# A change to a kernel

A Trainium2 kernel in Tile for eight cores. Each change is traced through the code before it is run; then its result is given, and at the end why.

## The inputs

From the reference program:

~~~python
D_MODEL = 1024
BATCH = 1
SEQ = 1024
DEPTH = 2
N_MIXERS = 2
GRID_W = 64
Q_BLOCK = 128
EPS = 1e-6
A_HEAD_DIM = 64
A_N_HEADS = D_MODEL // (2 * A_HEAD_DIM)
A_ROT = A_HEAD_DIM // 4
ROPE_THETA_1D = 500000.0
B_HEAD_DIM = 128
B_N_HEADS = D_MODEL // B_HEAD_DIM
B_N_KV = max(1, B_N_HEADS // 4)
B_GROUP = B_N_HEADS // B_N_KV
ROPE_THETA_AXIAL = 10000.0
D_FF = -(-8 * D_MODEL // (3 * 256)) * 256
N_A_LAYERS = (DEPTH + 1) // 2
N_B_LAYERS = DEPTH // 2
kernel_name = "hybrid_diffattn_axialgqa_adaln_encoder"
_drawn_inputs = setup_float32
def setup_float32(seed: int = 0) -> dict:
    key = jax.random.key(0)
    ks = jax.random.split(key, 24)
    f32 = jnp.float32
    D = D_MODEL
    nrm = lambda k, shape, s: jax.random.normal(k, shape, f32) * s
    b_qkv_out = B_N_HEADS * B_HEAD_DIM + 2 * B_N_KV * B_HEAD_DIM
    return {
        "x": nrm(ks[0], (BATCH, SEQ, D), 1.0),
        "c": nrm(ks[1], (BATCH, D), 1.0),
        "ada_w": nrm(ks[2], (DEPTH, D, 6 * D), 0.5 * D ** -0.5),
        "ada_b": nrm(ks[3], (DEPTH, 6 * D), 0.01),
        "norm1_g": 1.0 + nrm(ks[4], (DEPTH, D), 0.02),
        "norm2_g": 1.0 + nrm(ks[5], (DEPTH, D), 0.02),
        "a_w_qkv": nrm(ks[6], (N_A_LAYERS, D, 3 * D), D ** -0.5),
        "a_w_o": nrm(ks[7], (N_A_LAYERS, D, D), D ** -0.5),
        "a_lam_q1": nrm(ks[8], (N_A_LAYERS, A_HEAD_DIM), 0.1),
        "a_lam_k1": nrm(ks[9], (N_A_LAYERS, A_HEAD_DIM), 0.1),
        "a_lam_q2": nrm(ks[10], (N_A_LAYERS, A_HEAD_DIM), 0.1),
        "a_lam_k2": nrm(ks[11], (N_A_LAYERS, A_HEAD_DIM), 0.1),
        "a_subln_g": 1.0 + nrm(ks[12], (N_A_LAYERS, 2 * A_HEAD_DIM), 0.02),
        "b_w_qkv": nrm(ks[13], (N_B_LAYERS, D, b_qkv_out), D ** -0.5),
        "b_w_o": nrm(ks[14], (N_B_LAYERS, B_N_HEADS * B_HEAD_DIM, D), (B_N_HEADS * B_HEAD_DIM) ** -0.5),
        "b_qnorm_g": 1.0 + nrm(ks[15], (N_B_LAYERS, B_HEAD_DIM), 0.02),
        "b_knorm_g": 1.0 + nrm(ks[16], (N_B_LAYERS, B_HEAD_DIM), 0.02),
        "f_w_in": nrm(ks[17], (DEPTH, D, 2 * D_FF), D ** -0.5),
        "f_w_out": nrm(ks[18], (DEPTH, D_FF, D), D_FF ** -0.5),
        "final_g": 1.0 + nrm(ks[19], (D,), 0.02),
    }
def setup_float32(seed=0):
    import zlib
    import numpy as np
    out = dict(_drawn_inputs(seed))
    spreads = {}
    factors = {'ada_b': 3.309,
     'norm1_g': 8.0,
     'norm2_g': 6.912,
     'a_lam_q1': 6.535,
     'a_lam_k1': 8.0,
     'a_lam_q2': 64.0,
     'a_subln_g': 8.0,
     'b_qnorm_g': 8.0,
     'b_knorm_g': 8.0,
     'final_g': 8.307,
     'a_lam_k2': 8.0}
    for name, (base, spread) in spreads.items():
        noise = np.random.default_rng([zlib.crc32(name.encode()), seed]).standard_normal(out[name].shape)
        drawn = base * np.exp(spread * noise) if base else spread * noise
        out[name] = __import__('jax').numpy.asarray(drawn.astype(out[name].dtype))
    for name, factor in factors.items():
        out[name] = (out[name] * factor).astype(out[name].dtype)
    return out
def setup_inputs():
    return {k: jnp.asarray(v).astype(jnp.bfloat16) for k, v in setup_float32(0).items()}
~~~

## The kernel

This version passes the check below.

~~~python
import math
import ml_dtypes
import numpy as np
from concourse import bass, mybir
from concourse.kernels.custom_comms.mesh import (
    tile_mesh_allgather_device,
    tile_mesh_alltoall_device,
)
GROUPS = [list(range(8))]
S = 1024
D = 1024
P = 128
NT = 8
FF = 2816
EPS = 1e-6
LAM_INIT = [0.8 - 0.6 * math.exp(-0.3 * i) for i in range(2)]
F32 = mybir.dt.float32
F16 = mybir.dt.float16
BF16 = mybir.dt.bfloat16
F32R = mybir.dt.float32r
ENG = mybir.EngineType
ALU = mybir.AluOpType
ACTF = mybir.ActivationFunctionType
AX = mybir.AxisListType
RING = 11
def input_shard_spec():
    return {}
def _tables():
    t = np.arange(S)
    half = 8
    fr = 500000.0 ** (-np.arange(half, dtype=np.float32) / half)
    ang = t[:, None].astype(np.float32) * fr[None].astype(np.float32)
    c, s = np.cos(ang), np.sin(ang)
    ra = np.stack([np.concatenate([c, c], 1), np.concatenate([-s, s], 1)], 1)
    ra = ra.reshape(NT, P, 2, 16).transpose(1, 2, 0, 3).reshape(P, 2 * NT * 16)
    half = 32
    fr = 10000.0 ** (-np.arange(half, dtype=np.float32) / half)
    ar = (t // 64)[:, None].astype(np.float32) * fr[None].astype(np.float32)
    ac = (t % 64)[:, None].astype(np.float32) * fr[None].astype(np.float32)
    cb = np.concatenate([np.cos(ar), np.cos(ar), np.cos(ac), np.cos(ac)], 1)
    sb = np.concatenate([-np.sin(ar), np.sin(ar), -np.sin(ac), np.sin(ac)], 1)
    rb = np.concatenate([cb, sb], 1)
    return ra.astype(np.float32), rb.astype(np.float32)
def kernel(tc, ins, outs):
    nc = tc.nc
    out = outs[0]
    ra_np, rb_np = _tables()
    ra_d = nc.inline_tensor(ra_np, name="rope_a")
    rb_d = nc.inline_tensor(rb_np, name="rope_b")
    idh_d = nc.inline_tensor(np.eye(P, dtype=np.float16), name="ident_h")
    idb_d = nc.inline_tensor(np.eye(P).astype(ml_dtypes.bfloat16), name="ident_b")
    pid_s = nc.sync.partition_id()
    pid_a = nc.scalar.partition_id()
    V, A, G, T = nc.vector, nc.scalar, nc.gpsimd, nc.tensor
    import contextlib
    es = contextlib.ExitStack()
    with es:
        cst = es.enter_context(tc.sbuf_pool(name="cst", bufs=1))
        wring = es.enter_context(tc.sbuf_pool(name="wring", bufs=RING))
        psum = es.enter_context(tc.psum_pool(name="psum", bufs=1))
        def psA(name):
            return psum.tile([P, 1024], F32, name=name, tag="A", bufs=3)
        def psB(name, dt=F32, n=None):
            n = n or (512 if dt == F32 else 1024)
            return psum.tile([P, n], dt, name=name, tag="B", bufs=2)
        def after(a, b):
            tc.add_manual_dep(a.ins, b.ins.name, mybir.DependencyInfo(mybir.DependencyClass.Sync, mybir.DependencyReason.DATA), reason="order")
        def ordered():
            return tc.manual_schedule(engines={ENG.PE, ENG.DVE, ENG.Activation})
        gate_ins = [None]
        items = []
        def add_item(name, parts):
            items.append((name, parts))
        def wo_items(nm, w):
            for h in range(2):
                add_item(
                    f"{nm}{h}",
                    [
                        (
                            2 * q * 1024,
                            2 * 1024,
                            w[0][(h * 4 + 2 * q) * P : (h * 4 + 2 * q + 2) * P, :].rearrange("(k p) n -> p k n", p=P),
                        )
                        for q in range(2)
                    ],
                )
        def ffn_items(l):
            wi, w2 = ins["f_w_in"][l], ins["f_w_out"][l]
            def o_item(j):
                add_item(
                    f"f{l}_o{j}",
                    [
                        (2 * q * 1024, 2048, w2[j * 512 + q * 256 : j * 512 + (q + 1) * 256, :].rearrange("(k p) n -> p k n", p=P))
                        for q in range(2 if j < 5 else 1)
                    ],
                )
            for j in range(6):
                if j < 5:
                    for gu in range(2):
                        c0 = gu * FF + j * 512
                        add_item(
                            f"f{l}_{'gu'[gu]}{j}",
                            [
                                (4 * q * 512, 4 * 512, wi[q * 512 : (q + 1) * 512, c0 : c0 + 512].rearrange("(k p) n -> p k n", p=P))
                                for q in range(2)
                            ],
                        )
                else:
                    add_item(
                        f"f{l}_gu{j}",
                        [
                            (gu * 2048, 2048, wi[:, gu * FF + j * 512 : gu * FF + j * 512 + 256].rearrange("(k p) n -> p k n", p=P))
                            for gu in range(2)
                        ],
                    )
                if j:
                    o_item(j - 1)
            o_item(5)
        adw = ins["ada_w"]
        add_item("adar", [(0, 4096, adw[0][:, bass.ds(pid_s * 512 + 2048, 512)].rearrange("(k p) n -> p k n", p=P))])
        for h in range(2):
            add_item(f"ada1{h}", [(0, 3072, adw[1][:, bass.ds(pid_s * 768 + h * 384, 384)].rearrange("(k p) n -> p k n", p=P))])
        wo_items("woA", ins["a_w_o"])
        ffn_items(0)
        for c in (0, 1, 2):
            add_item(
                f"wb{c}",
                [
                    (4 * q * 512, 2048, ins["b_w_qkv"][0][q * 512 : (q + 1) * 512, c * 512 : (c + 1) * 512].rearrange("(k p) n -> p k n", p=P))
                    for q in range(2)
                ],
            )
        wo_items("woB", ins["b_w_o"])
        ffn_items(1)
        ring = {}
        nxt = [0]
        def prefetch(upto):
            while nxt[0] < min(upto, len(items)):
                name, parts = items[nxt[0]]
                t = wring.tile([P, 4096], BF16, name=name, tag="w")
                for off, ln, src in parts:
                    n = src.shape[2]
                    dma = nc.sync.dma_start(out=t[:, off : off + ln].rearrange("p (k n) -> p k n", n=n), in_=src)
                    if gate_ins[0] is not None:
                        after(dma, gate_ins[0])
                ring[name] = t
                nxt[0] += 1
        used = [0]
        def take(name):
            assert items[used[0]][0] == name, (items[used[0]][0], name)
            prefetch(used[0] + 1)
            used[0] += 1
            return ring[name]
        def ahead():
            prefetch(used[0] + RING)
        idh = cst.tile([P, P], F16, name="idh")
        idb = cst.tile([P, P], BF16, name="idb")
        idr = cst.tile([P, P], F32R, name="idr")
        vec = cst.tile([P, P], BF16, name="vec")
        cvec = cst.tile([16, P], BF16, name="cvec")
        wsrc = cst.tile([P, 512], F16, name="wsrc")
        V.memset(wsrc[:], 1.0)
        ones_h = cst.tile([P, P], F16, name="ones_h")
        rope_a = cst.tile([P, 2, NT, 16], F32, name="rope_a_s")
        rope_b = cst.tile([P, 2, P], F32, name="rope_b_s")
        lamv = cst.tile([P, 4, 64], BF16, name="lamv")
        gqk = cst.tile([P, 2, P], BF16, name="gqk")
        fin_g = cst.tile([P, D], BF16, name="fin_g")
        x_own = cst.tile([P, D], BF16, name="x_own")
        xres = cst.tile([P, D], F32, name="xres")
        mod0 = cst.tile([P, 48], F32, name="mod0")
        mod1 = cst.tile([P, 48], F32, name="mod1")
        vT = cst.tile([P, P], F32, name="vT")
        nhalf = cst.tile([P, 16], F32, name="nhalf")
        warm = cst.tile([P, 2], F32, name="warm")
        V.memset(ones_h[:], 1.0)
        V.memset(nhalf[:], -0.5)
        V.memset(warm[:], 0.0)
        A.dma_start(out=cvec[0:8, :], in_=ins["c"][0].rearrange("(k n) -> k n", n=P))
        A.dma_start(out=cvec[8:9, :], in_=ins["a_subln_g"][:, :])
        A.dma_start(out=idb[:], in_=idb_d[:, :])
        A.dma_start(out=vec[0:96, :], in_=ins["ada_b"][:, :].rearrange("l (b n) -> (l b) n", n=P))
        A.dma_start(out=vec[96:112, :], in_=ins["norm1_g"][:, :].rearrange("l (b n) -> (l b) n", n=P))
        A.dma_start(out=vec[112:128, :], in_=ins["norm2_g"][:, :].rearrange("l (b n) -> (l b) n", n=P))
        att = es.enter_context(contextlib.ExitStack())
        apool = att.enter_context(tc.sbuf_pool(name="apool", bufs=1))
        qk = apool.tile([P, NT, 256], F32R, name="qk")
        vv = apool.tile([P, NT, P], F16, name="vv")
        qT = apool.tile([P, S], F32R, name="qT")
        kT = apool.tile([P, S], F32R, name="kT")
        p1 = contextlib.ExitStack()
        xp = p1.enter_context(tc.sbuf_pool(name="xp", bufs=1))
        ada_u = xp.tile([P, 8, 256], BF16, name="ada_u")
        nc.sync.dma_start(out=ada_u[:], in_=adw[0][:, bass.ds(pid_s * 256, 256)].rearrange("(k p) n -> p k n", p=P))
        nc.sync.dma_start(out=x_own[:], in_=ins["x"][0][bass.ds(pid_s * P, P), :])
        wa = xp.tile([P, 8, 384], BF16, name="wa")
        for j in range(3):
            nc.sync.dma_start(
                out=wa[:, :, j * P : (j + 1) * P],
                in_=ins["a_w_qkv"][0][:, bass.ds(pid_s * P + j * D, P)].rearrange("(k p) n -> p k n", p=P),
            )
        xn = []
        def load_x(t):
            xt = xp.tile([P, D], BF16, name=f"xn{t}", tag="xn", bufs=5)
            d = nc.sync.dma_start(out=xt[:], in_=ins["x"][0, t * P : (t + 1) * P, :])
            if gate_ins[0] is not None:
                after(d, gate_ins[0])
            xn.append(xt)
        load_x(0)
        cps = psB("cps", BF16)
        T.transpose(cps[:, 0:9], cvec[0:9, :], idb[0:9, 0:9])
        cc = cst.tile([P, 9], F32, name="cc")
        V.tensor_copy(cc[:], cps[:, 0:9])
        th = cst.tile([P, 8], F32, name="th")
        V.tensor_scalar(out=th[:], in0=cc[:, 0:8], scalar1=-1.0, scalar2=87.0, op0=ALU.mult, op1=ALU.min)
        A.activation(th[:], th[:], ACTF.Exp)
        V.tensor_scalar(out=th[:], in0=th[:], scalar1=1.0, scalar2=None, op0=ALU.add)
        V.reciprocal(th[:], th[:])
        cond = cst.tile([P, 8], F16, name="cond")
        V.tensor_tensor(out=cond[:], in0=th[:], in1=cc[:, 0:8], op=ALU.mult)
        sub_g = cst.tile([P, 1], F32, name="sub_g")
        V.tensor_scalar(out=sub_g[:], in0=cc[:, 8:9], scalar1=1.0 - LAM_INIT[0], scalar2=None, op0=ALU.mult)
        vps = psB("vps", BF16)
        T.transpose(vps[:, 0:P], vec[:], idb[:])
        V.tensor_copy(vT[:], vps[:, 0:P])
        def matvec(ps, col, w, b):
            for k in range(8):
                T.matmul(ps[:, col : col + 1], lhsT=w[:, k, b * P : (b + 1) * P], rhs=cond[:, k : k + 1], start=(k == 0), stop=(k == 7))
        m1s = cst.tile([P, 3], F32, name="m1s")
        m1r = cst.tile([P, 8, 3], F32, name="m1r")
        junk = xp.tile([P, D], BF16, name="junk")
        A.activation(junk[:], x_own[:], ACTF.Square, accum_out=m1s[:, 2:3])
        mps = psB("mps")
        for b in range(2):
            matvec(mps, b, ada_u, b)
        V.tensor_copy(m1s[:, 0:2], mps[:, 0:2])
        with nc.named_scope("x_mod1"):
            tile_mesh_allgather_device(tc, m1r[:], m1s[:], "R p f -> S p R f", replica_groups=GROUPS)
        got1 = V.tensor_tensor(out=mod0[:, 0:16].rearrange("p (r f) -> p r f", f=2), in0=m1r[:, :, 0:2], in1=vT[:, 0:16].rearrange("p (r f) -> p r f", f=2), op=ALU.add)
        gate_ins[0] = got1
        rstd = cst.tile([P, 8], F32, name="rstd")
        ssq = cst.tile([P, 8], F32, name="ssq")
        V.tensor_scalar(out=ssq[:], in0=m1r[:, :, 2], scalar1=1.0 / D, scalar2=EPS, op0=ALU.mult, op1=ALU.add)
        G.tensor_tensor(out=rstd[:], in0=ssq[:], in1=nhalf[:, 0:8], op=ALU.pow)
        gs = cst.tile([P, 4, 8], F32, name="gs")
        def make_gs(i, mod, sc, gcol):
            V.scalar_tensor_tensor(out=gs[:, i, :], in0=mod[:, sc * 8 : sc * 8 + 8], scalar=1.0, in1=vT[:, gcol : gcol + 8], op0=ALU.add, op1=ALU.mult)
        make_gs(0, mod0, 1, 96)
        load_x(1)
        nc.sync.dma_start(out=idh[:], in_=idh_d[:, :])
        nc.sync.dma_start(out=rope_a[:], in_=ra_d[:, :].rearrange("p (a t f) -> p a t f", a=2, t=NT))
        load_x(2)
        for i, nm in enumerate(("a_lam_q1", "a_lam_k1", "a_lam_q2", "a_lam_k2")):
            nc.sync.dma_start(out=lamv[:, i, :], in_=ins[nm][0].partition_broadcast(P))
        for t in range(3, NT):
            load_x(t)
        xTs = [wring.tile([P, 2, S], F32R, name=f"xT{k}", tag="w") for k in range(4)]
        prefetch(RING - 4)
        gate_ins[0] = None
        nc.sync.dma_start(out=rope_b[:], in_=rb_d[bass.ds(pid_s * P, P), :].rearrange("p (a f) -> p a f", a=2))
        for i, nm in enumerate(("b_qnorm_g", "b_knorm_g")):
            nc.sync.dma_start(out=gqk[:, i, :], in_=ins[nm][0].partition_broadcast(P))
        nc.sync.dma_start(out=fin_g[:], in_=ins["final_g"][:].partition_broadcast(P))
        wah = xp.tile([P, 8, 384], F32R, name="wah")
        shb = xp.tile([P, 8, P], F16, name="shb")
        bias = xp.tile([P, 384], F32, name="bias")
        def x_tile(t):
            tp = psum.tile([P, 8, P], BF16, name="xtp", tag="A", bufs=3)
            for k in range(8):
                T.transpose(tp[:, k, :], xn[t][:, k * P : (k + 1) * P], idb[:])
            sl = slice(t * P, (t + 1) * P)
            for h in range(2):
                A.copy(xTs[2 + h][:, :, sl], tp[:, 4 + 2 * h : 6 + 2 * h, :])
                V.tensor_copy(xTs[h][:, :, sl], tp[:, 2 * h : 2 * h + 2, :])
        def qkv_tile(t):
            qp = qps[t]
            V.scalar_tensor_tensor(out=qk[:, t, :], in0=qp[:, 0:256], scalar=rstd[:, t : t + 1], in1=bias[:, 0:256], op0=ALU.mult, op1=ALU.add)
            V.scalar_tensor_tensor(out=vv[:, t, :], in0=qp[:, 256:384], scalar=rstd[:, t : t + 1], in1=bias[:, 256:384], op0=ALU.mult, op1=ALU.add)
            v4 = qk[:, t, :].rearrange("p (g f) -> p g f", f=64)
            r1 = xp.tile([P, 4, 16], F32, name="r1", bufs=2)
            r2 = xp.tile([P, 4, 16], F32, name="r2", bufs=2)
            cb = rope_a[:, 0, t : t + 1, :].to_broadcast([P, 4, 16])
            sb0 = rope_a[:, 1, t : t + 1, 0:8].to_broadcast([P, 4, 8])
            sb1 = rope_a[:, 1, t : t + 1, 8:16].to_broadcast([P, 4, 8])
            G.tensor_tensor(out=r1[:], in0=v4[:, :, 0:16], in1=cb, op=ALU.mult)
            G.tensor_tensor(out=r2[:, :, 0:8], in0=v4[:, :, 8:16], in1=sb0, op=ALU.mult)
            G.tensor_tensor(out=r2[:, :, 8:16], in0=v4[:, :, 0:8], in1=sb1, op=ALU.mult)
            G.tensor_tensor(out=v4[:, :, 0:16], in0=r1[:], in1=r2[:], op=ALU.add)
        def qk_T(t):
            qkp = psB("qkp")
            T.matmul(qkp[:, 0:P], lhsT=qk[:, t, 0:P], rhs=idr[:], start=True, stop=True)
            T.matmul(qkp[:, P : 2 * P], lhsT=qk[:, t, P:256], rhs=idr[:], start=True, stop=True)
            sl = slice(t * P, (t + 1) * P)
            A.activation(qT[:, sl], qkp[:, 0:P], ACTF.Copy, scale=0.125)
            A.copy(kT[:, sl], qkp[:, P : 2 * P])
        with ordered():
            x_tile(0)
            for k in range(8):
                if k % 3 == 2:
                    A.activation(wah[:, k, :], wa[:, k, :], ACTF.Copy, scale=gs[:, 0, k : k + 1])
                else:
                    V.tensor_scalar(out=wah[:, k, :], in0=wa[:, k, :], scalar1=gs[:, 0, k : k + 1], scalar2=None, op0=ALU.mult)
            A.copy(shb[:], mod0[:, 0:8].unsqueeze(2).to_broadcast([P, 8, P]))
            qps = {}
            def qkv_mm(t):
                qps[t] = psA("qp")
                for k in range(8):
                    T.matmul(qps[t][:, 0:384], lhsT=xTs[k // 2][:, k % 2, t * P : (t + 1) * P], rhs=wah[:, k, :], start=(k == 0), stop=(k == 7))
            qkv_mm(0)
            bps = psB("bps")
            for k in range(8):
                T.matmul(bps[:, 0:384], lhsT=shb[:, k, :], rhs=wa[:, k, :], start=(k == 0), stop=(k == 7))
            V.tensor_copy(bias[:], bps[:, 0:384])
            x_tile(1)
            for t in range(NT + 2):
                if t < NT:
                    qkv_tile(t)
                if t + 1 < NT:
                    qkv_mm(t + 1)
                if t + 2 < NT:
                    x_tile(t + 2)
                if t == 0:
                    V.tensor_copy(idr[:], idh[:])
                if t >= 2:
                    qk_T(t - 2)
        ldot = cst.tile([P, 2], F32, name="ldot")
        ljunk = cst.tile([P, 64], F32, name="ljunk")
        for i in range(2):
            V.tensor_tensor_reduce(out=ljunk[:], in0=lamv[:, 2 * i, :], in1=lamv[:, 2 * i + 1, :], scale=1.0, scalar=0.0, op0=ALU.mult, op1=ALU.add, accum_out=ldot[:, i : i + 1])
        lex = cst.tile([P, 2], F32, name="lex")
        A.activation(lex[:], ldot[:], ACTF.Exp)
        lam = cst.tile([P, 4], F32, name="lam")
        V.tensor_tensor(out=lam[:, 0:1], in0=lex[:, 0:1], in1=lex[:, 1:2], op=ALU.subtract)
        V.tensor_scalar(out=lam[:, 0:1], in0=lam[:, 0:1], scalar1=LAM_INIT[0], scalar2=None, op0=ALU.add)
        V.tensor_scalar(out=lam[:, 1:2], in0=lam[:, 0:1], scalar1=-1.0, scalar2=None, op0=ALU.mult)
        V.tensor_tensor(out=lam[:, 2:3], in0=lam[:, 0:1], in1=lam[:, 1:2], op=ALU.max)
        V.tensor_scalar(out=lam[:, 2:3], in0=lam[:, 2:3], scalar1=1.0, scalar2=None, op0=ALU.max)
        coef = cst.tile([P, 2], F32, name="coef")
        V.reciprocal(coef[:, 0:1], lam[:, 2:3])
        V.tensor_tensor(out=coef[:, 1:2], in0=lam[:, 1:2], in1=coef[:, 0:1], op=ALU.mult)
        idc = cst.tile([P, 2, P], F32, name="idc")
        for c in range(2):
            V.tensor_scalar(out=idc[:, c, :], in0=idh[:], scalar1=coef[:, c : c + 1], scalar2=None, op0=ALU.mult)
        lsq = cst.tile([P, 3], F32, name="lsq")
        V.tensor_tensor(out=lsq[:, 0:1], in0=coef[:, 0:1], in1=coef[:, 0:1], op=ALU.mult)
        V.tensor_scalar(out=lsq[:, 0:1], in0=lsq[:, 0:1], scalar1=EPS, scalar2=1e-30, op0=ALU.mult, op1=ALU.add)
        V.tensor_scalar(out=lsq[:, 1:2], in0=coef[:, 0:1], scalar1=1.8446742e19, scalar2=None, op0=ALU.mult)
        V.tensor_tensor(out=lsq[:, 1:2], in0=lsq[:, 1:2], in1=lsq[:, 1:2], op=ALU.mult)
        m2s = cst.tile([P, 10], F32, name="m2s")
        m2r = cst.tile([P, 8, 10], F32, name="m2r")
        tabC = cst.tile([P, 2, P], F32, name="tabC")
        tabS = cst.tile([P, 2, P], F32, name="tabS")
        p1.close()
        send = apool.tile([P, 8, P], F16, name="sendA")
        recv = cst.tile([P, 8, P], F16, name="recvA")
        apool = att.enter_context(tc.sbuf_pool(name="apool2", bufs=1, reuse_waits="tile"))
        shifts = [None, (mod0, 3), (mod1, 0), (mod1, 3)]
        def make_gate(pool, l, k):
            mod = (mod0, mod1)[l]
            base = (2, 5)[k] * 8
            gate = cst.tile([P, D], F32, name=f"gate{l}{k}", tag=f"gate{k}")
            dg = pool.tile([P, 8, P], F16, name="dg")
            for b in range(8):
                V.tensor_scalar(out=dg[:, b, :], in0=idh[:], scalar1=mod[:, base + b : base + b + 1], scalar2=None, op0=ALU.mult)
            for h in range(2):
                gp = psB("gp")
                T.matmul(gp[:], lhsT=ones_h[:], rhs=dg[:, 4 * h : 4 * h + 4, :].rearrange("p a b -> p (a b)"), start=True, stop=True)
                A.copy(gate[:, h * 512 : (h + 1) * 512], gp[:])
            return gate
        class Softmax:
            def __init__(self, pool, ncomp, q_of, k_of, idc):
                self.pool, self.ncomp, self.q_of, self.k_of, self.idc = pool, ncomp, q_of, k_of, idc
                self.sp, self.nm, self.Pc, self.dg, self.w, self.L = {}, {}, {}, {}, {}, {}
            def scores(self, i, c):
                if i >= NT:
                    return
                sp = psA("sp")
                for h in range(2):
                    T.matmul(sp[:, h * 512 : (h + 1) * 512], lhsT=self.q_of(c, i), rhs=self.k_of(c, h), start=True, stop=True)
                nm = self.pool.tile([P, 1], F32, name="nm", bufs=4)
                V.tensor_reduce(out=nm[:], in_=sp[:], axis=AX.X, op=ALU.max, negate=True)
                self.sp[i, c], self.nm[i, c] = sp, nm
            def exp(self, i, c):
                if i >= NT:
                    return
                pt = self.pool.tile([P, S], F16, name="pt", bufs=2 * self.ncomp + 2)
                L = self.pool.tile([P, 1], F32, name="L", bufs=4)
                A.activation(pt[:], self.sp[i, c][:], ACTF.Exp, bias=self.nm[i, c][:], scale=1.0, accum_out=L[:])
                self.Pc[i, c], self.L[i, c] = pt, L
            def diag(self, i, c):
                if i >= NT:
                    return
                rl = self.pool.tile([P, 1], F32, name="rl", bufs=4)
                V.reciprocal(rl[:], self.L[i, c][:])
                d = self.pool.tile([P, P], F16, name="dgc", bufs=4)
                G.tensor_scalar(out=d[:], in0=self.idc[c], scalar1=rl[:], scalar2=None, op0=ALU.mult)
                self.dg[i, c] = d
            def transposed(self, i, hh, eng):
                if hh == 0:
                    self.w[i] = self.pool.tile([P, 8, P], F16, name="wT", bufs=2)
                tp = psB("tp")
                for kk in range(4):
                    k = hh * 4 + kk
                    for c in range(self.ncomp):
                        T.matmul(tp[:, kk * P : (kk + 1) * P], lhsT=self.Pc[i, c][:, k * P : (k + 1) * P], rhs=self.dg[i, c][:], start=(c == 0), stop=(c == self.ncomp - 1))
                dst = self.w[i][:, hh * 4 : hh * 4 + 4, :].rearrange("p a b -> p (a b)")
                if eng == "A":
                    A.copy(dst, tp[:])
                else:
                    V.tensor_copy(dst, tp[:])
        smA = Softmax(
            apool, 2,
            lambda c, i: qT[c * 64 : (c + 1) * 64, i * P : (i + 1) * P],
            lambda c, h: kT[c * 64 : (c + 1) * 64, h * 512 : (h + 1) * 512],
            [idc[:, c, :] for c in range(2)],
        )
        ohs = {}
        def pv_A(i):
            op = psB("op")
            for k in range(8):
                T.matmul(op[:, 0:P], lhsT=smA.w[i][:, k, :], rhs=vv[:, k, :], start=(k == 0), stop=(k == 7))
            oc = apool.tile([P, P], F32, name="oc", bufs=3)
            V.tensor_copy(oc[:], op[:, 0:P])
            ohs[i] = [None, oc, None]
        def subln(i):
            oc = ohs[i][1]
            os_ = apool.tile([P, 4], F32, name="os", bufs=3)
            oj = apool.tile([P, P], F32, name="oj", bufs=2)
            A.activation(oj[:], oc[:], ACTF.Square, accum_out=os_[:, 0:1])
            G.tensor_scalar(out=os_[:, 1:2], in0=os_[:, 0:1], scalar1=1.0 / P, scalar2=lsq[:, 0:1], op0=ALU.mult, op1=ALU.add)
            G.tensor_tensor(out=os_[:, 2:3], in0=os_[:, 1:2], in1=nhalf[:, 0:1], op=ALU.pow)
            (V if i == NT - 1 else G).tensor_scalar(out=os_[:, 3:4], in0=os_[:, 0:1], scalar1=lsq[:, 1:2], scalar2=None, op0=ALU.is_le)
            ohs[i][0] = os_
        def out_A(i):
            os_, oc, _ = ohs[i]
            oh = ohs[i][2] = apool.tile([P, P], F16, name="oh", bufs=2)
            V.tensor_scalar(out=oh[:], in0=oc[:], scalar1=os_[:, 2:3], scalar2=os_[:, 3:4], op0=ALU.mult, op1=ALU.mult)
        def tr_A(i):
            otp = psB("otp", F16)
            T.transpose(otp[:, 0:P], ohs[i][2][:], idh[:])
            ohs[i][1] = otp
        def send_A(i):
            otp = ohs[i][1]
            A.activation(send[:, i, :], otp[:, 0:P], ACTF.Copy, scale=sub_g[:, 0:1])
        def mods(i):
            mp = psB("mps2")
            if i < 2:
                w = ring["adar"] if i else take("adar")
                for b in range(2):
                    matvec(mp, b, w[:].rearrange("p (k n) -> p k n", n=512), 2 * i + b)
                V.tensor_copy(m2s[:, 2 * i : 2 * i + 2], mp[:, 0:2])
            else:
                w = take(f"ada1{i - 2}")
                for b in range(3):
                    matvec(mp, b, w[:, 0:3072].rearrange("p (k n) -> p k n", n=384), b)
                V.tensor_copy(m2s[:, 4 + 3 * (i - 2) : 7 + 3 * (i - 2)], mp[:, 0:3])
            ahead()
        with ordered():
            smA.scores(0, 0)
            smA.scores(0, 1)
            smA.exp(0, 0)
            smA.scores(1, 0)
            mods(0)
            mods(1)
            smA.diag(0, 0)
            smA.exp(0, 1)
            smA.diag(0, 1)
            for i in range(NT + 2):
                smA.exp(i + 1, 0)
                smA.scores(i + 1, 1)
                smA.diag(i + 1, 0)
                if 1 <= i <= NT:
                    subln(i - 1)
                if i < NT:
                    smA.transposed(i, 0, "A")
                smA.exp(i + 1, 1)
                if i < NT:
                    smA.transposed(i, 1, "V")
                smA.scores(i + 2, 0)
                if i >= 2:
                    tr_A(i - 2)
                    send_A(i - 2)
                smA.diag(i + 1, 1)
                if i < NT:
                    pv_A(i)
                if 1 <= i <= NT:
                    out_A(i - 1)
                if i < 2:
                    mods(i + 2)
                if i == 2:
                    with nc.named_scope("x_mod2"):
                        tile_mesh_allgather_device(tc, m2r[:], m2s[:], "R p f -> S p R f", replica_groups=GROUPS)
        V.tensor_tensor(out=mod0[:, 16:48].rearrange("p (r f) -> p r f", f=4), in0=m2r[:, :, 0:4], in1=vT[:, 16:48].rearrange("p (r f) -> p r f", f=4), op=ALU.add)
        V.tensor_tensor(out=mod1[:].rearrange("p (r f) -> p r f", f=6), in0=m2r[:, :, 4:10], in1=vT[:, 48:96].rearrange("p (r f) -> p r f", f=6), op=ALU.add)
        make_gs(1, mod0, 4, 112)
        make_gs(2, mod1, 1, 104)
        make_gs(3, mod1, 4, 120)
        V.tensor_copy(xres[:], x_own[:])
        with nc.named_scope("x_oA"):
            tile_mesh_alltoall_device(tc, recv[:], send[:], replica_groups=GROUPS)
        g00 = make_gate(apool, 0, 0)
        A.activation(warm[:, 0:1], recv[:, 0, 0:1], ACTF.Silu)
        att.close()
        rows = es.enter_context(tc.sbuf_pool(name="rows", bufs=1))
        CH = [(0, 512), (512, 256), (768, 256)]
        KORD = (0, 4, 1, 5, 2, 6, 3, 7)
        def keep_warm(n):
            wp = psB("wp")
            for _ in range(n):
                T.matmul(wp[:], lhsT=ones_h[:], rhs=wsrc[:], start=True, stop=True)
        class Row:
            def __init__(self, last=False):
                self.tmps = []
                self.st = rows.tile([P, 6], F32, name="st", bufs=2)
                self.xr = xres if last else rows.tile([P, D], F32R, name="xr", bufs=2)
            def chunk(self, j, ps, gate):
                c0, n = CH[j]
                sl = slice(c0, c0 + n)
                tmp = rows.tile([P, 512], F32, name="tmp", bufs=3)
                V.tensor_tensor(out=tmp[:, 0:n], in0=ps[:, sl], in1=gate[:, sl], op=ALU.mult)
                V.tensor_tensor(out=self.xr[:, sl], in0=xres[:, sl], in1=tmp[:, 0:n], op=ALU.add)
                jk = rows.tile([P, 512], F16, name="jk", bufs=2)
                A.activation(jk[:, 0:n], self.xr[:, sl], ACTF.Square, accum_out=self.st[:, j : j + 1])
                self.tmps.append((sl, tmp[:, 0:n]))
            def commit(self):
                for sl, tmp in self.tmps:
                    G.tensor_tensor(out=xres[:, sl], in0=xres[:, sl], in1=tmp, op=ALU.add)
            def rstd32(self):
                st = self.st
                V.tensor_scalar(out=st[:, 3:4], in0=st[:, 0:1], scalar1=st[:, 1:2], scalar2=D * EPS, op0=ALU.add, op1=ALU.add)
                V.tensor_tensor(out=st[:, 4:5], in0=st[:, 3:4], in1=st[:, 2:3], op=ALU.add)
                G.tensor_tensor(out=st[:, 5:6], in0=st[:, 4:5], in1=nhalf[:, 0:1], op=ALU.pow)
                return st[:, 5:6]
            def norm_T(self, gi):
                r = self.rstd32()
                mod, m = shifts[gi]
                self.commit()
                dr = rows.tile([P, P], F32R, name="dr", bufs=2)
                V.tensor_scalar(out=dr[:], in0=idr[:], scalar1=r, scalar2=32.0, op0=ALU.mult, op1=ALU.mult)
                tps = [psB("ntp") for _ in range(2)]
                ht = rows.tile([P, 8, P], F16, name="ht", bufs=2)
                for kk in range(4):
                    for hh in range(2):
                        k = hh * 4 + kk
                        T.matmul(tps[hh][:, kk * P : (kk + 1) * P], lhsT=self.xr[:, k * P : (k + 1) * P], rhs=dr[:], start=True, stop=True)
                for kk in range(4):
                    for hh in range(2):
                        k = hh * 4 + kk
                        g_, s_ = gs[:, gi, k : k + 1], mod[:, m * 8 + k : m * 8 + k + 1]
                        src = tps[hh][:, kk * P : (kk + 1) * P]
                        if hh == 0:
                            V.tensor_scalar(out=ht[:, k, :], in0=src, scalar1=g_, scalar2=s_, op0=ALU.mult, op1=ALU.add)
                        else:
                            A.activation(ht[:, k, :], src, ACTF.Identity, scale=g_, bias=s_)
                return ht
        def out_proj(nm, rc, gate):
            row = Row()
            yp = psA("yp")
            ws = [take(f"{nm}{hh}") for hh in range(2)]
            for j, (c0, n) in enumerate(CH):
                for k in range(8):
                    T.matmul(yp[:, c0 : c0 + n], lhsT=rc[:, k, :], rhs=ws[k // 4][:, (k % 4) * 1024 + c0 : (k % 4) * 1024 + c0 + n], start=(k == 0), stop=(k == 7))
                row.chunk(j, yp, gate)
            ahead()
            return row
        def ffn(l, row, gate, mid=None):
            ht = row.norm_T(1 + 2 * l)
            yp = psA("fy")
            row2 = Row(last=(l == 1))
            def first(j):
                gp = psA("gu")
                n = 512 if j < 5 else 256
                if j < 5:
                    for gu in range(2):
                        w = take(f"f{l}_{'gu'[gu]}{j}")
                        for k in KORD:
                            T.matmul(gp[:, gu * 512 : gu * 512 + 512], lhsT=ht[:, k, :], rhs=w[:, k * 512 : (k + 1) * 512], start=(k == 0), stop=(k == 7))
                        ahead()
                else:
                    w = take(f"f{l}_gu{j}")
                    for gu in range(2):
                        for k in range(8):
                            T.matmul(gp[:, gu * 512 : gu * 512 + 256], lhsT=ht[:, k, :], rhs=w[:, gu * 2048 + k * 256 : gu * 2048 + (k + 1) * 256], start=(k == 0), stop=(k == 7))
                    ahead()
                sg = rows.tile([P, 512], F32, name="sg", bufs=2)
                A.activation(sg[:, 0:n], gp[:, 0:n], ACTF.Silu)
                ah = rows.tile([P, 512], F16, name="ah", bufs=2)
                V.tensor_tensor(out=ah[:, 0:n], in0=gp[:, 512 : 512 + n], in1=sg[:, 0:n], op=ALU.mult)
                return ah
            def transposed(j, ah):
                nk = 4 if j < 5 else 2
                tp = psB("ftp", F16)
                for k in range(nk):
                    T.transpose(tp[:, k * P : (k + 1) * P], ah[:, k * P : (k + 1) * P], idh[:])
                at = rows.tile([P, 512], F16, name="at", bufs=2)
                V.tensor_copy(at[:, 0 : nk * P], tp[:, 0 : nk * P])
                return at
            def second(j, at, w, h):
                nk = 4 if j < 5 else 2
                for k in range(nk):
                    T.matmul(yp[:, h * 512 : (h + 1) * 512], lhsT=at[:, k * P : (k + 1) * P], rhs=w[:, k * 1024 + h * 512 : k * 1024 + (h + 1) * 512], start=(j == 0 and k == 0), stop=(j == 5 and k == nk - 1))
            prev = None
            for j in range(6):
                ah = first(j)
                if j == 1 and mid is not None:
                    mid()
                if prev is not None:
                    at = transposed(j - 1, prev)
                    w = take(f"f{l}_o{j - 1}")
                    second(j - 1, at, w, 0)
                    if j < 5:
                        second(j - 1, at, w, 1)
                        ahead()
                prev = ah
            at5 = transposed(5, prev)
            w5 = take(f"f{l}_o5")
            second(5, at5, w5, 0)
            row2.chunk(0, yp, gate)
            second(4, at, w, 1)
            second(5, at5, w5, 1)
            ahead()
            row2.chunk(1, yp, gate)
            row2.chunk(2, yp, gate)
            return row2
        rowA = out_proj("woA", recv, g00)
        def tables():
            for i, sc in enumerate((P ** -0.5, 1.0)):
                V.scalar_tensor_tensor(out=tabC[:, i, :], in0=rope_b[:, 0, :], scalar=sc, in1=gqk[:, i, :], op0=ALU.mult, op1=ALU.mult)
                gv = gqk[:, i, :].rearrange("p (r h f) -> p r h f", r=2, h=2)
                sv = rope_b[:, 1, :].rearrange("p (r h f) -> p r h f", r=2, h=2)
                ov = tabS[:, i, :].rearrange("p (r h f) -> p r h f", r=2, h=2)
                for h in range(2):
                    V.scalar_tensor_tensor(out=ov[:, :, h, :], in0=sv[:, :, h, :], scalar=sc, in1=gv[:, :, 1 - h, :], op0=ALU.mult, op1=ALU.mult)
        with contextlib.ExitStack() as gpx:
            gpl = gpx.enter_context(tc.sbuf_pool(name="gpl", bufs=1))
            g01 = make_gate(gpl, 0, 1)
            rowA2 = ffn(0, rowA, g01, mid=tables)
        bp = contextlib.ExitStack()
        bpool = bp.enter_context(tc.sbuf_pool(name="bpool", bufs=1))
        PAY = 384
        sendB = bpool.tile([P, 8, PAY], F16, name="sendB")
        recvB = bpool.tile([P, 8, PAY], F16, name="recvB")
        ht = rowA2.norm_T(2)
        held = []
        for c in (0, 1, 2):
            w = take(f"wb{c}")
            qp = psA("bq")
            for k in KORD:
                T.matmul(qp[:, 0:512], lhsT=ht[:, k, :], rhs=w[:, k * 512 : (k + 1) * 512], start=(k == 0), stop=(k == 7))
            nh = 2 if c == 2 else 4
            ti = 1 if c == 2 else 0
            if c == 2:
                for g in range(2):
                    src = qp[:, 256 + g * P : 256 + (g + 1) * P]
                    A.copy(sendB[:, 4 * g : 4 * g + 4, 256:384], src.unsqueeze(1).to_broadcast([P, 4, P]))
            ms = bpool.tile([P, 12], F32, name="ms", bufs=2)
            sq = bpool.tile([P, P], F32, name="sq", bufs=2)
            for a in range(nh):
                A.activation(sq[:], qp[:, a * P : (a + 1) * P], ACTF.Square, accum_out=ms[:, a : a + 1])
            V.tensor_scalar(out=ms[:, 4 : 4 + nh], in0=ms[:, 0:nh], scalar1=1.0 / P, scalar2=EPS, op0=ALU.mult, op1=ALU.add)
            G.tensor_tensor(out=ms[:, 8 : 8 + nh], in0=ms[:, 4 : 4 + nh], in1=nhalf[:, 0:nh], op=ALU.pow)
            t1 = bpool.tile([P, 4, P], F32, name="t1", bufs=2)
            t2 = bpool.tile([P, 4, P], F32, name="t2", bufs=2)
            qv = qp[:, 0 : nh * P].rearrange("p (a b) -> p a b", b=P)
            V.tensor_tensor(out=t1[:, 0:nh, :], in0=qv, in1=tabC[:, ti : ti + 1, :].to_broadcast([P, nh, P]), op=ALU.mult)
            qs = qv.rearrange("p a (r h f) -> p a r h f", r=2, h=2)
            to = t2[:, 0:nh, :].rearrange("p a (r h f) -> p a r h f", r=2, h=2)
            for h in range(2):
                tb = tabS[:, ti, :].rearrange("p (r h f) -> p r h f", r=2, h=2)[:, :, h, :]
                V.tensor_tensor(out=to[:, :, :, h, :], in0=qs[:, :, :, 1 - h, :], in1=tb.unsqueeze(1).to_broadcast([P, nh, 2, 32]), op=ALU.mult)
            qh = bpool.tile([P, 4, P], F32R, name="qh", bufs=2)
            V.tensor_tensor(out=qh[:, 0:nh, :], in0=t1[:, 0:nh, :], in1=t2[:, 0:nh, :], op=ALU.add)
            tp = psB("btp")
            for a in range(nh):
                dq = bpool.tile([P, P], F32R, name="dq", bufs=4)
                V.tensor_scalar(out=dq[:], in0=idr[:], scalar1=ms[:, 8 + a : 9 + a], scalar2=None, op0=ALU.mult)
                T.matmul(tp[:, a * P : (a + 1) * P], lhsT=qh[:, a, :], rhs=dq[:], start=True, stop=True)
            if c == 2:
                for g in range(2):
                    A.copy(sendB[:, 4 * g : 4 * g + 4, 128:256], tp[:, g * P : (g + 1) * P].unsqueeze(1).to_broadcast([P, 4, P]))
            else:
                A.copy(sendB[:, 4 * c : 4 * c + 4, 0:P], tp[:, 0:512].rearrange("p (a b) -> p a b", b=P))
        A.activation(warm[:, 0:1], sendB[:, 0, 128:129], ACTF.Exp, scale=0.0)
        with nc.named_scope("x_qkvB"):
            tile_mesh_alltoall_device(tc, recvB[:], sendB[:], replica_groups=GROUPS)
        send2 = bpool.tile([P, 8, P], F16, name="send2")
        recv2 = bpool.tile([P, 8, P], F16, name="recv2")
        smB = Softmax(
            bpool, 1,
            lambda c, i: recvB[:, i, 0:P],
            lambda c, h: recvB[:, 4 * h : 4 * h + 4, P : 2 * P],
            [idr[:].bitcast(F32)],
        )
        def pv_B(i):
            op = psB("opb")
            for k in range(8):
                T.matmul(op[:, 0:P], lhsT=recvB[:, k, 256:384], rhs=smB.w[i][:, k, :], start=(k == 0), stop=(k == 7))
            A.copy(send2[:, i, :], op[:, 0:P])
        with ordered():
            seen = V.tensor_copy(warm[:, 1:2], recvB[:, 0, 0:1])
            gate_ins[0] = seen
            ahead()
            gate_ins[0] = None
            smB.scores(0, 0)
            smB.scores(1, 0)
            smB.exp(0, 0)
            for i in range(NT + 2):
                smB.exp(i + 1, 0)
                if i < NT:
                    smB.diag(i, 0)
                smB.scores(i + 2, 0)
                if 1 <= i <= NT:
                    smB.transposed(i - 1, 0, "A")
                    smB.transposed(i - 1, 1, "V")
                if i >= 2:
                    pv_B(i - 2)
        with nc.named_scope("x_oB"):
            tile_mesh_alltoall_device(tc, recv2[:], send2[:], replica_groups=GROUPS)
        g10 = make_gate(bpool, 1, 0)
        A.activation(warm[:, 0:1], recv2[:, 0, 0:1], ACTF.Silu)
        rowB = out_proj("woB", recv2, g10)
        bp.close()
        with contextlib.ExitStack() as gpx:
            gpl = gpx.enter_context(tc.sbuf_pool(name="gpl2", bufs=1))
            g11 = make_gate(gpl, 1, 1)
            rowB2 = ffn(1, rowB, g11)
        r = rowB2.rstd32()
        fin = es.enter_context(tc.sbuf_pool(name="fin", bufs=1))
        fo = fin.tile([P, D], BF16, name="fo")
        allo = fin.tile([P, 8, D], BF16, name="allo")
        r32 = rows.tile([P, 1], F32, name="r32")
        V.tensor_scalar(out=r32[:], in0=r, scalar1=32.0, scalar2=None, op0=ALU.mult)
        V.scalar_tensor_tensor(out=fo[:], in0=xres[:], scalar=r32[:], in1=fin_g[:], op0=ALU.mult, op1=ALU.mult)
        with nc.named_scope("x_out"):
            tile_mesh_allgather_device(tc, allo[:], fo[:], "R p f -> S p R f", replica_groups=GROUPS)
        for h in range(2):
            nc.sync.dma_start(out=out[0].rearrange("(r p) f -> p r f", p=P)[:, 4 * h : 4 * h + 4, :], in_=allo[:, 4 * h : 4 * h + 4, :])
~~~

## The check

Each version is built for the chip and then run in the instruction-level simulator with its race detector on. The run must end, and the outputs must be finite and agree with the reference within bounds. A version can fail by a data race, a semaphore race, a deadlock, NaN or inf, wrong values, a read of memory that it has not written, or a refusal by the build. The simulator fills memory that was never written with NaN and refuses most reads of bytes that still belong to an earlier tile. Tile gives a tile its slot at its first write; tiles of one tag take their slots in the order in which the code first writes them, while other ready work may be reordered; a deadlock over slots is found when the kernel is built.

## Change 1, to the kernel above

~~~diff
--- before.py
+++ after.py
@@ -191,6 +191,8 @@
         p1 = contextlib.ExitStack()
         xp = p1.enter_context(tc.sbuf_pool(name="xp", bufs=1))
         ada_u = xp.tile([P, 8, 256], BF16, name="ada_u")
+        spx = contextlib.ExitStack()
+        spx.enter_context(tc.manual_schedule(engines={ENG.SP}))
         nc.sync.dma_start(out=ada_u[:], in_=adw[0][:, bass.ds(pid_s * 256, 256)].rearrange("(k p) n -> p k n", p=P))
         nc.sync.dma_start(out=x_own[:], in_=ins["x"][0][bass.ds(pid_s * P, P), :])
         wa = xp.tile([P, 8, 384], BF16, name="wa")
@@ -201,12 +203,13 @@
             )
         xn = []
         def load_x(t):
-            xt = xp.tile([P, D], BF16, name=f"xn{t}", tag="xn", bufs=5)
+            xt = xp.tile([P, D], BF16, name=f"xn{t}", tag="xn", bufs=8)
             d = nc.sync.dma_start(out=xt[:], in_=ins["x"][0, t * P : (t + 1) * P, :])
             if gate_ins[0] is not None:
                 after(d, gate_ins[0])
             xn.append(xt)
         load_x(0)
+        spx.close()
         cps = psB("cps", BF16)
         T.transpose(cps[:, 0:9], cvec[0:9, :], idb[0:9, 0:9])
         cc = cst.tile([P, 9], F32, name="cc")
@@ -246,6 +249,7 @@
         def make_gs(i, mod, sc, gcol):
             V.scalar_tensor_tensor(out=gs[:, i, :], in0=mod[:, sc * 8 : sc * 8 + 8], scalar=1.0, in1=vT[:, gcol : gcol + 8], op0=ALU.add, op1=ALU.mult)
         make_gs(0, mod0, 1, 96)
+        spx.enter_context(tc.manual_schedule(engines={ENG.SP}))
         load_x(1)
         nc.sync.dma_start(out=idh[:], in_=idh_d[:, :])
         nc.sync.dma_start(out=rope_a[:], in_=ra_d[:, :].rearrange("p (a t f) -> p a t f", a=2, t=NT))
@@ -261,6 +265,7 @@
         for i, nm in enumerate(("b_qnorm_g", "b_knorm_g")):
             nc.sync.dma_start(out=gqk[:, i, :], in_=ins[nm][0].partition_broadcast(P))
         nc.sync.dma_start(out=fin_g[:], in_=ins["final_g"][:].partition_broadcast(P))
+        spx.close()
         wah = xp.tile([P, 8, 384], F32R, name="wah")
         shb = xp.tile([P, 8, P], F16, name="shb")
         bias = xp.tile([P, 384], F32, name="bias")
@@ -302,6 +307,31 @@
                     V.tensor_scalar(out=wah[:, k, :], in0=wa[:, k, :], scalar1=gs[:, 0, k : k + 1], scalar2=None, op0=ALU.mult)
             A.copy(shb[:], mod0[:, 0:8].unsqueeze(2).to_broadcast([P, 8, P]))
             qps = {}
+            def lambdas():
+                ldot = cst.tile([P, 2], F32, name="ldot")
+                ljunk = cst.tile([P, 64], F32, name="ljunk")
+                for i in range(2):
+                    V.tensor_tensor_reduce(out=ljunk[:], in0=lamv[:, 2 * i, :], in1=lamv[:, 2 * i + 1, :], scale=1.0, scalar=0.0, op0=ALU.mult, op1=ALU.add, accum_out=ldot[:, i : i + 1])
+                lex = cst.tile([P, 2], F32, name="lex")
+                A.activation(lex[:], ldot[:], ACTF.Exp)
+                lam = cst.tile([P, 4], F32, name="lam")
+                V.tensor_tensor(out=lam[:, 0:1], in0=lex[:, 0:1], in1=lex[:, 1:2], op=ALU.subtract)
+                V.tensor_scalar(out=lam[:, 0:1], in0=lam[:, 0:1], scalar1=LAM_INIT[0], scalar2=None, op0=ALU.add)
+                V.tensor_scalar(out=lam[:, 1:2], in0=lam[:, 0:1], scalar1=-1.0, scalar2=None, op0=ALU.mult)
+                V.tensor_tensor(out=lam[:, 2:3], in0=lam[:, 0:1], in1=lam[:, 1:2], op=ALU.max)
+                V.tensor_scalar(out=lam[:, 2:3], in0=lam[:, 2:3], scalar1=1.0, scalar2=None, op0=ALU.max)
+                coef = cst.tile([P, 2], F32, name="coef")
+                V.reciprocal(coef[:, 0:1], lam[:, 2:3])
+                V.tensor_tensor(out=coef[:, 1:2], in0=lam[:, 1:2], in1=coef[:, 0:1], op=ALU.mult)
+                idc = cst.tile([P, 2, P], F32, name="idc")
+                for c in range(2):
+                    V.tensor_scalar(out=idc[:, c, :], in0=idh[:], scalar1=coef[:, c : c + 1], scalar2=None, op0=ALU.mult)
+                lsq = cst.tile([P, 3], F32, name="lsq")
+                V.tensor_tensor(out=lsq[:, 0:1], in0=coef[:, 0:1], in1=coef[:, 0:1], op=ALU.mult)
+                V.tensor_scalar(out=lsq[:, 0:1], in0=lsq[:, 0:1], scalar1=EPS, scalar2=1e-30, op0=ALU.mult, op1=ALU.add)
+                V.tensor_scalar(out=lsq[:, 1:2], in0=coef[:, 0:1], scalar1=1.8446742e19, scalar2=None, op0=ALU.mult)
+                V.tensor_tensor(out=lsq[:, 1:2], in0=lsq[:, 1:2], in1=lsq[:, 1:2], op=ALU.mult)
+                return coef, lsq, idc
             def qkv_mm(t):
                 qps[t] = psA("qp")
                 for k in range(8):
@@ -321,31 +351,10 @@
                     x_tile(t + 2)
                 if t == 0:
                     V.tensor_copy(idr[:], idh[:])
+                if t == 3:
+                    coef, lsq, idc = lambdas()
                 if t >= 2:
                     qk_T(t - 2)
-        ldot = cst.tile([P, 2], F32, name="ldot")
-        ljunk = cst.tile([P, 64], F32, name="ljunk")
-        for i in range(2):
-            V.tensor_tensor_reduce(out=ljunk[:], in0=lamv[:, 2 * i, :], in1=lamv[:, 2 * i + 1, :], scale=1.0, scalar=0.0, op0=ALU.mult, op1=ALU.add, accum_out=ldot[:, i : i + 1])
-        lex = cst.tile([P, 2], F32, name="lex")
-        A.activation(lex[:], ldot[:], ACTF.Exp)
-        lam = cst.tile([P, 4], F32, name="lam")
-        V.tensor_tensor(out=lam[:, 0:1], in0=lex[:, 0:1], in1=lex[:, 1:2], op=ALU.subtract)
-        V.tensor_scalar(out=lam[:, 0:1], in0=lam[:, 0:1], scalar1=LAM_INIT[0], scalar2=None, op0=ALU.add)
-        V.tensor_scalar(out=lam[:, 1:2], in0=lam[:, 0:1], scalar1=-1.0, scalar2=None, op0=ALU.mult)
-        V.tensor_tensor(out=lam[:, 2:3], in0=lam[:, 0:1], in1=lam[:, 1:2], op=ALU.max)
-        V.tensor_scalar(out=lam[:, 2:3], in0=lam[:, 2:3], scalar1=1.0, scalar2=None, op0=ALU.max)
-        coef = cst.tile([P, 2], F32, name="coef")
-        V.reciprocal(coef[:, 0:1], lam[:, 2:3])
-        V.tensor_tensor(out=coef[:, 1:2], in0=lam[:, 1:2], in1=coef[:, 0:1], op=ALU.mult)
-        idc = cst.tile([P, 2, P], F32, name="idc")
-        for c in range(2):
-            V.tensor_scalar(out=idc[:, c, :], in0=idh[:], scalar1=coef[:, c : c + 1], scalar2=None, op0=ALU.mult)
-        lsq = cst.tile([P, 3], F32, name="lsq")
-        V.tensor_tensor(out=lsq[:, 0:1], in0=coef[:, 0:1], in1=coef[:, 0:1], op=ALU.mult)
-        V.tensor_scalar(out=lsq[:, 0:1], in0=lsq[:, 0:1], scalar1=EPS, scalar2=1e-30, op0=ALU.mult, op1=ALU.add)
-        V.tensor_scalar(out=lsq[:, 1:2], in0=coef[:, 0:1], scalar1=1.8446742e19, scalar2=None, op0=ALU.mult)
-        V.tensor_tensor(out=lsq[:, 1:2], in0=lsq[:, 1:2], in1=lsq[:, 1:2], op=ALU.mult)
         m2s = cst.tile([P, 10], F32, name="m2s")
         m2r = cst.tile([P, 8, 10], F32, name="m2r")
         tabC = cst.tile([P, 2, P], F32, name="tabC")
~~~

### Trace

1. Hunks, in order.
 - (a) After `ada_u` is declared, an ExitStack `spx` opens `tc.manual_schedule(engines={ENG.SP})`. It covers the loads of `ada_u`, `x_own`, `wa` (three) and `xn0`.
 - (b) Tag `xn` goes from `bufs=5` to `bufs=8`, and `spx.close()` follows `load_x(0)`.
 - (c) `spx` is entered again before `load_x(1)`.
 - (d) `spx` is closed after the `fin_g` load. The second block thus holds the loads `xn1`..`xn7`, `idh`, `rope_a`, `lamv`, `prefetch(7)`, `rope_b`, `gqk` and `fin_g`.
 - (e) `lambdas()` is defined inside the first `with ordered():` and allocates `ldot, ljunk, lex, lam, coef, idc, lsq` from `cst`.
 - (f) It is called at `t == 3`, and the same lines are removed after the block.

2. Python names. Is an ExitStack usable after `close()`? Yes: `close()` unwinds the callbacks, and a later `enter_context` pushes a new one. Each `enter_context` has its own close, so neither SP block leaks into the collective between them or into `with ordered():`. `coef, lsq, idc = lambdas()` binds names in `kernel`, and t = 3 occurs in `range(10)`. The later readers are `subln` (`lsq[:, 0:1]`, `lsq[:, 1:2]`) and `[idc[:, c, :] for c in range(2)]`; both run after the loop. `lex`, `lam` and `ldot` become locals of `lambdas` and have no reader outside it.

3. Space. `xn` gains 3 × 2048 = 6144 bytes per partition. `xp` becomes: `ada_u` 4096, `wa` 6144, `xn` 16384, `junk` 2048, `wah` 12288, `shb` 2048, `bias` 1536, `r1`/`r2` 1024, which is 45568. `wring` is 11 × 8192 = 90112. `apool` is `qk` 8192, `vv` 2048, `qT` 4096, `kT` 4096, `sendA` 2048, which is 20480. `cst`, with both gates and `recvA`, comes to about 29.7 KB. The sum is about 186 KB. The Trainium skill's SBUF page gives about 208 KiB usable (212992 bytes), so about 27 KB is left. Any buffer of the mesh helpers is not printed, but the margin is wide. The moved `cst` tiles add nothing.

4. Slots of `xn`. With eight slots and eight loads, `xn0`..`xn7` each have their own slot, so no load waits for a transpose in `x_tile`. With five, `xn5` had to wait for `x_tile(0)`; under a fixed SP order that wait would have stood in front of the prefetches. Here it does not exist. `xp` closes at `p1.close()`, after the last `x_tile(7)` at t = 5 in code order, and Tile releases each tile after its readers.

5. Can the fixed SP order form a cycle? First block: `ada_u`, `x_own`, `wa`, `xn0` write fresh tiles and `gate_ins[0]` is None, so nothing waits for a slot or the gate. Second block: the loads made by `load_x` and `prefetch` carry `after(d, got1)`. `got1` is the DVE add that reads `m1r`, which needs the first all-gather, which needs `m1s`. `m1s` comes from `x_own`, `ada_u` and `cond`, all loaded by the first block or on the ACT queue. Nothing before `got1` needs a load of the second block: `got1` reads `vT`, and `cond` reads `cvec` and `idb`, both loaded by ACT. If the helper uses SP, its instructions are in front of the second block in the code and are dependencies of `got1`, so the scheduler must place them before `load_x(1)` is ready. No edge leads back.

6. Slots of `wring` in that block. `xTs` only declares four tiles; `prefetch(RING - 4)` writes seven items: `adar`, `ada10`, `ada11`, `woA0`, `woA1`, `f0_g0`, `f0_u0`. These are the first seven writes of tag `w`, and the four `xTs` first written in `x_tile(0)` take slots eight to eleven. So none of SP's fixed-order DMAs waits for a release, and `rope_b`, `gqk`, `fin_g` behind them cannot be blocked.

7. Do the inputs of `lambdas()` arrive? `lamv` is written by four DMAs and `idh` by one, all in the second SP block, in front of the `ordered()` block in the code. Tile tracks those writes and makes DVE wait. The four `lamv` DMAs cover indices 0..3, and the reads `2 * i` and `2 * i + 1` for i = 0, 1 are exactly those. No SP instruction ahead of them waits on DVE work inside the ordered block, only on `got1`.

8. In-order DVE and ACT around t = 3. DVE order: `qkv_tile(3)`, the `x_tile(5)` copies, then the two reduces to `ldot`, a wait for `lex`, and the rest. ACT order: the `x_tile(5)` copies, `lex`, then `qk_T(1)`. PE order: `qkv_mm(4)`, `x_tile(5)`, `qk_T(1)`. DVE waits for ACT's `lex`, which waits for `ldot`, already ahead on DVE, and for `x_tile(5)`'s transposes.
 Does PE reach these? Tag A sequence: x0 q0 x1 q1 x2 q2 x3 q3 x4 q4 x5, with three banks-pair slots. q4 and x5 take two slots of tiles in front of q4, whose last readers on DVE are at the latest `qkv_tile(3)`, ahead of `lambdas`. Both are released without `lambdas`. There is no cycle.

9. Next and last trips. At t = 4, `qkv_tile(4)` on DVE now stands behind `lambdas`, while PE `qkv_mm(5)` takes a slot whose last reader on DVE is ahead of `lambdas`. `x_tile(6)` can take x5's slot, copied out ahead of `lambdas`. `qk_T(1)` uses a `qkp` in tag B, evacuated by ACT, after `lex` on that engine. At t = 8 and 9 only `qk_T(6)` and `qk_T(7)` remain; `lambdas` is not involved.

10. Same-engine read after write in `lambdas`, for example `coef[:, 0:1]` used as scalar by the `idc` lines. The Trainium skill's VectorE page warns that such a chain needs a semaphore on silicon. These are tile accesses outside any critical section, so Tile tracks them and emits the semaphores; a fixed order does not drop data dependencies.

11. Operands and values. The moved instructions are textually unchanged: all in SBUF, `[P, n]` from partition 0, so both SBUF inputs start in one quadrant. `Exp` between `Copy` activations alters no data. `tensor_copy(idr)` at t = 0 stays in front of every `qk_T`. Nothing in PSUM is touched by the added lines.

12. Weighing. Eight slots remove the one wait that the SP order could have turned into a cycle, and the moved arithmetic reads only loaded data. The riskiest new access is the read of `lamv` and `idh` inside the ordered block; the DMAs in front of it, waiting only on `got1`, close it. What remains open is the behaviour of `manual_schedule` on SP, whose body is not printed. The forecast is a pass.

Verdict before the run: it passes the check (chance of passing: 88 in 100).

### Result

The version passed the check.

## Why change 1 passed

A near version deadlocked:

~~~text
concourse.bass_interp.DeadlockException: Deadlock detected!
Tile xn6_229 (needed by I-230, InstDMACopy from kernel.py::207) is waiting for a slot of tag 'xn' of pool 'xp' (bufs=5); all of that tag's slots are held by xn1_213, xn2_217, xn3_223, xn4_225, xn5_227.
If the tiles on a line above must be live at the same time, raise bufs= for their tag or give some of them another tag.
Core 0, ins I-232, InstDMACopy from kernel.py::207 deadlocked waiting for instruction I-230, InstDMACopy from kernel.py::207 to start in instruction I-232
Core 0, ins I-238, InstDMACopy from kernel.py::143 deadlocked waiting for instruction I-232, InstDMACopy from kernel.py::207 to start in instruction I-238
[cut]
~~~

From that version to this one:

~~~diff
--- before.py
+++ after.py
@@ -204,5 +204,5 @@
         xn = []
         def load_x(t):
-            xt = xp.tile([P, D], BF16, name=f"xn{t}", tag="xn", bufs=5)
+            xt = xp.tile([P, D], BF16, name=f"xn{t}", tag="xn", bufs=8)
             d = nc.sync.dma_start(out=xt[:], in_=ins["x"][0, t * P : (t + 1) * P, :])
             if gate_ins[0] is not None:
~~~

The risk is the second `manual_schedule(engines={ENG.SP})` block, where `load_x(1)` to `load_x(7)` stand ahead of `prefetch(RING - 4)` in a fixed order. `bufs=8` gives each of the eight `xn` tiles its own slot, so no load waits for a transpose.

With `bufs=5` the message shows `xn6_229` waiting while `xn1_213` to `xn5_227` hold all slots. I-232 waits behind I-230 (xn6's load), and I-238, likely the first `prefetch` DMA, behind I-232.

The rest of the cycle is cut from the message, so it is likely, from the code. The check's rule is that tiles of one tag are first written in code order. The `xT` tiles share tag `"w"` with the seven prefetched tiles and are first written after them. The copies of `x_tile(0)` thus wait for the prefetches, even with free slots. On PE `qkv_mm(0)` needs those copies and precedes `x_tile(1)`, whose transposes would release `xn1`. Fixed SP order closes the loop.

The passing kernel before change 1 also had `bufs=5`; there SP was not held to a fixed order, so a prefetch could go ahead of a waiting `xn` load.

The trace in hindsight. The forecast was right. Step 4 decided it: with five slots a waiting load would stand "in front of the prefetches", and with eight no load waits. Step 12 is too narrow in "the one wait": with five slots `xn5`, `xn6` and `xn7` each need a released slot. Step 4 names only the wait of `xn5`, which needs just `x_tile(0)`'s transposes. In the message `xn5_227` already holds a slot, and the stuck wait is that of `xn6_229`. Step 6 counts the seven prefetched tiles and the four `xTs` correctly, but omits that first writes of tag `"w"` keep code order, so the trace never shows how a stalled prefetch blocks `x_tile(0)` and returns to `xn1`. Step 5 rests on the unprinted mesh helper where it speaks of SP, and step 12 leaves `manual_schedule` open. The pass settles, for this build and simulator run, that neither made a deadlock; nothing about the chip follows.

To carry over. When a DMA queue is put in fixed order, check each slot wait on it against the loads behind it, including tiles of a shared tag whose first writes must follow those loads.
